# A change to a kernel

A Trainium2 kernel in raw Bass. Each change is traced through the code before it is run; then its result is given, and at the end why.

## The inputs

From the reference program:

~~~python
D_MODEL = 1024
BATCH = 1
SEQ = 512
DEPTH = 1
CHUNK = 64
Q_BLOCK = 128
DSA_WIDTH = D_MODEL // 2
DSA_HEAD_DIM = 64
DSA_HEADS = DSA_WIDTH // DSA_HEAD_DIM
IDX_HEADS = 8
IDX_DIM = 64
TOPK_MAX = 256
HG_WIDTH = D_MODEL - DSA_WIDTH
HG_DK = 128
HG_HEADS = HG_WIDTH // HG_DK
HG_DV = HG_WIDTH // HG_HEADS
D_FF = ((8 * D_MODEL // 3 + 255) // 256) * 256
ALPHA = (2.0 * DEPTH) ** 0.25
BETA = (8.0 * DEPTH) ** -0.25
LN_EPS = 1e-5
RMS_EPS = 1e-6
SPLIT_SIZES = (DSA_WIDTH, DSA_WIDTH, DSA_WIDTH, IDX_HEADS * IDX_DIM, IDX_DIM, IDX_HEADS,
               HG_HEADS * HG_DK, HG_HEADS * HG_DK, HG_WIDTH, HG_WIDTH)
D_PROJ = sum(SPLIT_SIZES)
kernel_name = "hybrid_dsa_hgrn2_deepnorm_block"
_drawn_inputs = setup_inputs
def setup_inputs(seed: int = 0) -> dict:
    key = jax.random.key(seed)
    keys = jax.random.split(key, 16)
    f32 = jnp.float32
    x = jax.random.normal(keys[0], (BATCH, SEQ, D_MODEL), f32)
    col_scale = []
    for j, s in enumerate(SPLIT_SIZES):
        col_scale.append(jnp.full((s,), BETA if j in (2, 8) else 1.0, f32))
    col_scale = jnp.concatenate(col_scale)
    w_in = jax.random.normal(keys[1], (DEPTH, D_MODEL, D_PROJ), f32) * (D_MODEL ** -0.5) * col_scale
    w_out = jax.random.normal(keys[2], (DEPTH, D_MODEL, D_MODEL), f32) * (D_MODEL ** -0.5) * BETA
    hg_lb_logits = 0.1 * jax.random.normal(keys[3], (DEPTH + 1, HG_HEADS * HG_DK), f32)
    hg_norm_g = 1.0 + 0.02 * jax.random.normal(keys[4], (DEPTH, HG_WIDTH), f32)
    ln1_g = 1.0 + 0.02 * jax.random.normal(keys[5], (DEPTH, D_MODEL), f32)
    ln1_b = 0.02 * jax.random.normal(keys[6], (DEPTH, D_MODEL), f32)
    w_gate = jax.random.normal(keys[7], (DEPTH, D_MODEL, D_FF), f32) * (D_MODEL ** -0.5) * BETA
    w_up = jax.random.normal(keys[8], (DEPTH, D_MODEL, D_FF), f32) * (D_MODEL ** -0.5) * BETA
    w_down = jax.random.normal(keys[9], (DEPTH, D_FF, D_MODEL), f32) * (D_FF ** -0.5) * BETA
    ln2_g = 1.0 + 0.02 * jax.random.normal(keys[10], (DEPTH, D_MODEL), f32)
    ln2_b = 0.02 * jax.random.normal(keys[11], (DEPTH, D_MODEL), f32)
    return {"x": x, "w_in": w_in, "w_out": w_out, "hg_lb_logits": hg_lb_logits,
            "hg_norm_g": hg_norm_g, "ln1_g": ln1_g, "ln1_b": ln1_b, "w_gate": w_gate,
            "w_up": w_up, "w_down": w_down, "ln2_g": ln2_g, "ln2_b": ln2_b}
def setup_inputs(seed=0):
    import zlib
    import numpy as np
    out = dict(_drawn_inputs(seed))
    spreads = {}
    factors = {'hg_lb_logits': 3.249,
     'hg_norm_g': 8.0,
     'ln1_g': 2.694,
     'ln1_b': 2.732,
     'ln2_g': 2.921,
     'ln2_b': 2.83}
    for name, (base, spread) in spreads.items():
        noise = np.random.default_rng([zlib.crc32(name.encode()), seed]).standard_normal(out[name].shape)
        drawn = base * np.exp(spread * noise) if base else spread * noise
        out[name] = __import__('jax').numpy.asarray(drawn.astype(out[name].dtype))
    for name, factor in factors.items():
        out[name] = (out[name] * factor).astype(out[name].dtype)
    return out
~~~

## The kernel

This version passes the check below. Parts that the changes do not touch are left out, as marked.

~~~python
from contextlib import ExitStack
import concourse.bass as bass
from concourse import mybir
F32 = mybir.dt.float32
F32R = mybir.dt.float32r
I32 = mybir.dt.int32
ALU = mybir.AluOpType
ACT = mybir.ActivationFunctionType
P = 128
SEQ, D = 512, 1024
TILES = SEQ // P
KT = D // P
HEADS, DH = 8, 64
TOPK = 128
HG = 4
CH = 64
NCH = SEQ // CH
FF = 2816
FT = FF // P
ALPHA = 2.0 ** 0.25
LN_EPS, RMS_EPS = 1e-5, 1e-6
IDX_SCALE = (64 ** -0.5) * (8 ** -0.5)
NEG = -3.0e38
TAKEN = -3.4e38
FAR = -1.0e30
LEVELS = [32, 16, 8, 4, 2, 1]
IN_SLABS = [("iq", 1536, 256), ("iq", 1792, 256), ("ik", 2048, 72),
# ... lines 28 to 31 left out
N_IN = len(IN_SLABS)
OUT_SLABS = [(4, 0), (0, 0), (4, 1), (0, 1)]
W0 = N_IN
G0 = W0 + len(OUT_SLABS)
NPAIR = FT // 2
D0 = G0 + 2 * NPAIR
DOWN_ROWS = [(half, f) for half in range(2) for f in range(FT)]
NDOWN = len(DOWN_ROWS) // 4
UNITS = [(n, u, kind) for n, (kind, _, w) in enumerate(IN_SLABS) for u in range(2 if w == 256 else 1)]
NU = len(UNITS)
FIRST = {kind: min(j for j, v in enumerate(UNITS) if v[2] == kind) for _, _, kind in UNITS}
INDEX_AT = FIRST["hf"] + 1
TURN_TILES = (3, 2, 1)
SELECT_STEPS = [(r, op, i) for r in range(TOPK // 8) for op in ("max", "take") for i in TURN_TILES]
SELECT_A_UNIT = 4
DIAG_AT = 14
LEVEL_AT = [15 + 2 * l for l in range(len(LEVELS))]
KD_AT = 29
U_AT = [31, 32]
STEPS = HEADS * TILES
NPROB = 5
def build(nc, x, w_in, w_out, hg_lb_logits, hg_norm_g, ln1_g, ln1_b, w_gate, w_up, w_down,
          ln2_g, ln2_b, out):
    x_d = x.rearrange("a (i p) d -> p (a i) d", p=P)
    out_d = out.rearrange("a (i p) d -> p (a i) d", p=P)
    win_d = w_in.rearrange("a (k p) n -> p (a k) n", p=P)
    wout_d = w_out.rearrange("a (k p) n -> p (a k) n", p=P)
    gate_d = w_gate.rearrange("a (k p) n -> p (a k) n", p=P)
    up_d = w_up.rearrange("a (k p) n -> p (a k) n", p=P)
    down_d = w_down.rearrange("a (f p) n -> p (a f) n", p=P)
    with ExitStack() as ctx:
        def sem(name):
            return ctx.enter_context(nc.semaphore(name))
        top = [16512]
        def at(name, shape, dt, offset):
            return nc.alloc_sbuf_tensor_at(name, shape, dt, offset=offset)
        def keep(name, shape, dt=F32):
            size = 4
            for s in shape[1:]:
                size *= s
            t = at(name, shape, dt, top[0])
            top[0] += (size + 31) // 32 * 32
            assert top[0] <= 229344, (name, top[0])
            return t
        ctx.enter_context(nc.sbuf_tensor("arena", [P, 52000], F32))
        ident = keep("ident", [P, P])
        mean_w = keep("mean_w", [P, P])
# ... lines 79 to 93 left out
        rinv = keep("rinv", [P, STEPS])
# ... lines 95 to 100 left out
        eps_rms = keep("eps_rms", [P, 1])
# ... lines 102 to 106 left out
        zone = top[0]
# ... lines 108 to 111 left out
        GT = keep("GT", [P, HG, SEQ])
        kkT = keep("kkT", [P, HG, SEQ])
        hgT = keep("hgT", [P, HG, SEQ])
        AT = keep("AT", [P, HG * TILES, P])
        kdN = keep("kdN", [P, HG * TILES, P])
        sq = keep("sq", [P, HG, SEQ])
        qT = keep("qT", [P, 4, SEQ])
        kT = keep("kT", [P, 4, SEQ])
# ... lines 120 to 124 left out
        probs = keep("probs", [P, NPROB, SEQ])
        o = zone + 16384
        iqT = at("iqT", [P, 4, SEQ], F32, o)
        ikT = at("ikT", [P, SEQ], F32, o + 8192)
        rel = at("rel", [P, 2, SEQ], F32, o + 10240)
        iwT = at("iwT", [P, SEQ], F32, o + 14336)
        state = at("state", [P, HG, NCH - 1, P], F32, o)
        probsT = at("probsT", [P, 2, TILES, SEQ], F32, zone + 32768)
        oT = at("oT", [P, HG, SEQ], F32, zone + 65536)
        vtmp = at("vtmp", [P, 2, SEQ], F32, zone + 73728)
        x_in = at("x_in", [P, TILES, D], F32, zone + 81920)
        x1 = at("x1", [P, TILES, D], F32, zone)
        g1 = at("g1", [P, D], F32, o)
        b1 = at("b1", [P, D], F32, o + 4096)
        g2 = at("g2", [P, D], F32, o + 8192)
# ... lines 140 to 148 left out
        ps = ctx.enter_context(nc.psum_tensor("ps", [P, 8, 512], F32))
# ... lines 150 to 156 left out
        unit_done, unit_out = sem("unit_done"), sem("unit_out")
        vturn, vturn_out = sem("vturn"), sem("vturn_out")
        iw_turned, iw_ready = sem("iw_turned"), sem("iw_ready")
        idx_done, rel_done, acc_done = sem("idx_done"), sem("rel_done"), sem("acc_done")
        topk_step, mask_ready = sem("topk_step"), sem("mask_ready")
        qk_done, biased, masked = sem("qk_done"), sem("biased"), sem("masked")
        exp_done, rinv_done, normed = sem("exp_done"), sem("rinv_done"), sem("normed")
        pT_done, pT_out = sem("pT_done"), sem("pT_out")
        pv_done, a_hi_done, a_lo_done = sem("pv_done"), sem("a_hi_done"), sem("a_lo_done")
        lb_step, lb_exp = sem("lb_step"), sem("lb_exp")
        f_done, kk_done, ln_done, G_done = sem("f_done"), sem("kk_done"), sem("ln_done"), sem("G_done")
        hg_scaled = sem("hg_scaled")
        A_clear, A_step = sem("A_clear"), sem("A_step")
# ... lines 170 to 175 left out
        o_ps, o_out, sq_done, ms_ps, rms_ln, rms_done = (
            sem(s) for s in ("o_ps", "o_out", "sq_done", "ms_ps", "rms_ln", "rms_done"))
# ... lines 178 to 188 left out
        def size_of(n):
            return KT * IN_SLABS[n][2] if n < N_IN else 2048
        def wait_used(eng, n):
            if n < N_IN:
                eng.wait_ge(unit_done, sum(1 for m, _, _ in UNITS if m <= n))
            elif n < G0 - 1:
                eng.wait_ge(out_used, n - W0 + 1)
            elif n < G0:
                eng.wait_ge(mix_done, TILES)
            elif n < D0:
                eng.wait_ge(ff_ps, 2 * (n - G0) + 2)
            else:
                eng.wait_ge(down_used, n - D0 + 1)
        def sc(i):
            return score[:, SC0[i]:SC0[i] + P * (i + 1)]
        def runs(q):
            half, f = DOWN_ROWS[4 * q]
            a = min(4, FT - f)
            return [((0, a), (f, f + a))] + ([((a, 4), (0, 4 - a))] if a < 4 else [])
        @block.sync
        def _(sp):
            def load(n, parts):
                if n >= 2:
                    sp.wait_ge(lo_done, n - 1)
                for dst, src in parts:
                    sp.dma_start(dst, src).then_inc(raw_loaded[n % 2], 16)
            def load_in(n):
                _, c, w = IN_SLABS[n]
                load(n, [(raw[:, n % 2, 0:KT * w].rearrange("p (k n) -> p k n", k=KT), win_d[:, :, c:c + w])])
            def load_out(q):
                k0, half = OUT_SLABS[q]
                load(W0 + q, [(raw[:, (W0 + q) % 2, :].rearrange("p (k n) -> p k n", k=4),
                               wout_d[:, k0:k0 + 4, half * 512:half * 512 + 512])])
# ... lines 222 to 226 left out
            load_out(1)
            sp.wait_ge(o_ps, HG)
            for i in range(TILES):
                sp.dma_start(x1[:, i, :], x_d[:, i, :]).then_inc(x1_loaded[i], 16)
# ... lines 231 to 252 left out
        def _(pe):
            mm, turn = nc.tensor.matmul, nc.tensor.transpose
            def three(o, a_hi, a_lo, b_hi, b_lo, first, end):
                mm(o, a_hi, b_hi, start=first, stop=False)
                mm(o, a_hi, b_lo, start=False, stop=False)
                return mm(o, a_lo, b_hi, start=False, stop=end)
# ... lines 259 to 269 left out
            def product(o, slab, u, m, w, end_sem, wait_x=None):
                for kt in range(KT):
                    if wait_x is not None:
                        pe.wait_ge(wait_x, kt + 1)
                    c = kt * w + u * P
                    last = three(o, w_hi[:, slab, c:c + m], w_lo[:, slab, c:c + m], xT_hi[:, kt, :], xT_lo[:, kt, :],
                                 kt == 0, kt == KT - 1)
                last.then_inc(end_sem, 1)
            def unit(j):
                n, u, kind = UNITS[j]
                w = IN_SLABS[n][2]
                m = min(w, P)
                if u == 0:
                    pe.wait_ge(lo_done, n + 1)
                if j >= 2:
                    pe.wait_ge(unit_out, j - 1)
                product(ps[0:m, j % 2, :], n % 2, u, m, w, unit_done, xT_lo_done if j == 0 else None)
            def turn_v(t):
                pe.wait_ge(unit_out, (FIRST["hi"] + t if t < 4 else FIRST["dv"] + t - 4) + 1)
                if t >= 2:
                    pe.wait_ge(vturn_out, t - 1)
                for i in range(TILES):
                    last = turn(ps[:, 4 + t % 2, i * P:(i + 1) * P], vtmp[:, t % 2, i * P:(i + 1) * P], ident[:])
                last.then_inc(vturn, 1)
            def index():
                pe.wait_ge(unit_out, FIRST["ik"] + 1)
                for i in range(TILES):
                    last = turn(ps[:, 4, i * 8:i * 8 + 8], iwT[0:8, i * P:(i + 1) * P], ident[0:8, 0:8])
                last.then_inc(iw_turned, 1)
                for j in range(HEADS * len(TURN_TILES)):
                    h, i = j // 3, TURN_TILES[j % 3]
                    a = 64 * (h % 2)
                    if j >= 2:
                        pe.wait_ge(rel_done, j - 1)
                    mm(ps[:, 2 + j % 2, 0:P * (i + 1)], iqT[a:a + 64, h // 2, i * P:(i + 1) * P],
                       ikT[a:a + 64, 0:P * (i + 1)], start=True, stop=True).then_inc(idx_done, 1)
            def pair(t, p):
                return t[:, p // 4, (p % 4) * P:(p % 4 + 1) * P]
            def diagonal():
                pe.wait_ge(unit_out, FIRST["hq"] + HG)
                pe.wait_ge(kk_done, HG)
                pe.wait_ge(rel_done, HEADS * len(TURN_TILES))
                for p in range(HG * TILES):
                    bank = (6, 7, 2, 3)[p // 4]
                    last = mm(ps[:, bank, (p % 4) * P:(p % 4 + 1) * P], pair(kkT, p), pair(hqT, p),
                              start=(p % 4 == 0), stop=(p % 4 == 3), skip_group_check=True)
                    if p % 4 == 3:
                        last.then_inc(diag_ps, 1)
            def level(l):
                m = LEVELS[l]
                pe.wait_ge(lev_mul, 2 * (l + 1))
                pe.wait_ge(A_step, 4 + 2 * l)
                for p in range(HG * TILES):
                    X = pair(E1 if l % 2 else E0, p)
                    second = X.rearrange("p (b t) -> p b t", t=2 * m)[:, :, m:2 * m]
                    o = ps[:, 2 + p // 8, (p % 8) * CH:(p % 8 + 1) * CH].rearrange("p (b t) -> p b t", t=m)
                    last = mm(o, X, second, start=(p % 8 == 0), stop=(p % 8 == 7), skip_group_check=True)
                    if p % 8 == 7:
                        last.then_inc(lev_ps, 1)
            def turn_kd():
                pe.wait_ge(kd_mul, 1)
                pe.wait_ge(A_step, 4 + 2 * len(LEVELS))
                for p in range(HG * TILES):
                    bank = (6, 7, 2, 3)[p // 4]
                    last = turn(ps[:, bank, (p % 4) * P:(p % 4 + 1) * P], pair(kkT, p), ident[:])
                    if p % 4 == 3:
                        last.then_inc(kd_ps, 1)
            def chunk_sums(h0):
                pe.wait_ge(kd_out, HG)
                if h0:
                    pe.wait_ge(state_step, 2 * (NCH - 1))
                pe.wait_ge(vturn_out, HG)
                for h in (h0, h0 + 1):
                    for c in range(NCH - 1):
                        b, f = CH * (c % 2), (c // 2) * P
                        last = mm(ps[:, (2, 6)[h % 2] + c % 2, f:f + P], kdN[b:b + CH, 4 * h + c // 2, :],
                                  hvN[b:b + CH, c // 2, h * P:(h + 1) * P], start=(c < 2), stop=(c >= NCH - 3),
                                  skip_group_check=True)
                last.then_inc(U_ps, 1)
            def outputs():
                pe.wait_ge(qg_mul, 1)
                pe.wait_ge(vturn_out, 2 * HG)
                pe.wait_ge(state_step, 4 * (NCH - 1))
                for h in range(HG):
                    bank = 4 + h
                    for p in range(TILES):
                        mm(ps[:, bank, p * P:(p + 1) * P], hvN[:, p, h * P:(h + 1) * P], AT[:, 4 * h + p, :],
                           start=(p == 0), stop=False, skip_group_check=True)
                    for c in range(1, NCH):
                        last = mm(ps[:, bank, c * CH:(c + 1) * CH], state[:, h, c - 1, :], hqT[:, h, c * CH:(c + 1) * CH],
                                  start=False, stop=(c == NCH - 1), skip_group_check=True)
                    last.then_inc(o_ps, 1)
            for j in range(NU):
                unit(j)
# ... lines 364 to 371 left out
                if j in LEVEL_AT:
                    level(LEVEL_AT.index(j))
                if j == KD_AT:
                    turn_kd()
                if j in U_AT:
                    chunk_sums(2 * U_AT.index(j))
            turn_v(2 * HG - 1)
            outputs()
            pe.wait_ge(unit_out, NU)
            for h in range(HG):
                pe.wait_ge(sq_done, h + 1)
                mm(ps[:, h, :], mean_w[:], sq[:, h, :], start=True, stop=True).then_inc(ms_ps, 1)
            def qk(a):
                h, i = a // 4, a % 4
                b = 64 * (h % 2)
                if a == 0:
                    pe.wait_ge(sq_done, HG)
                    pe.wait_ge(o_out, HG)
                if a >= 2:
                    pe.wait_ge(biased, a - 1)
                mm(ps[:, 4 + a % 2, 0:P * (i + 1)], qT[b:b + 64, h // 2, i * P:(i + 1) * P],
                   kT[b:b + 64, h // 2, 0:P * (i + 1)], start=True, stop=True).then_inc(qk_done, 1)
            def turn_p(a):
                i = a % 4
                pe.wait_ge(normed, a + 1)
                if a >= 2:
                    pe.wait_ge(pT_out, a - 1)
                for j in range(i + 1):
                    last = turn(ps[:, 6 + a % 2, j * P:(j + 1) * P], probs[:, a % NPROB, j * P:(j + 1) * P], ident[:])
                last.then_inc(pT_done, 1)
            def pv(h):
                pe.wait_ge(pT_out, 4 * h + 4)
                g, b = h // 2, 64 * (h % 2)
                if h == 0:
                    pe.wait_ge(rms_ln, HG)
                if h >= 4:
                    pe.wait_ge(a_lo_done, g - 1)
                for j in range(TILES):
                    last = mm(ps[b:b + 64, 2 + g % 2, j * P:SEQ], vN[:, j, h * DH:(h + 1) * DH],
                              probsT[:, h % 2, j, j * P:SEQ], start=(j == 0), stop=(j == TILES - 1))
                last.then_inc(pv_done, 1)
            for s in range(STEPS + 7):
                if s < STEPS:
                    qk(s)
                if 0 <= s - 3 < STEPS:
                    turn_p(s - 3)
                if s - 8 >= 0 and (s - 8) % 4 == 0 and (s - 8) // 4 < HEADS - 1:
                    pv((s - 8) // 4)
            def mix(q):
                n = W0 + q
                k0, half = OUT_SLABS[q]
                pe.wait_ge(lo_done, n + 1)
                order = [(kk, i) for kk in range(4) for i in range(TILES)]
                if q == 3:
                    order = [(kk, i) for i in range(TILES) for kk in range(4)]
                for kk, i in order:
                    c, r = slice(i * P, (i + 1) * P), slice(kk * 512, (kk + 1) * 512)
                    last = three(ps[:, (4 if half == 0 else 0) + i, :], xT_hi[:, k0 + kk, c], xT_lo[:, k0 + kk, c],
                                 w_hi[:, n % 2, r], w_lo[:, n % 2, r], k0 == 4 and kk == 0, k0 == 0 and kk == 3)
                    if q == 1 and kk == 3 and i < TILES - 1 or q == 3 and kk == 3:
                        last.then_inc(mix_half if q == 1 else mix_done, 1)
                if q < 3:
                    last.then_inc(out_used, 1)
            pe.wait_ge(pT_out, STEPS)
            pe.wait_ge(r_lo, HG)
            mix(0)
            pv(HEADS - 1)
            pe.wait_ge(a_lo_done, 4)
            for q in (1, 2, 3):
                mix(q)
            for i in range(TILES):
                pe.wait_ge(ln_norm, i + 1)
                for kt in range(4):
                    last = turn(ps[:, 4 + kt, i * P:(i + 1) * P], x1n[:, i, kt * P:(kt + 1) * P], ident[:])
# ... lines 446 to 482 left out
        def _(act):
            def cp(o, i, scale=1.0):
                return nc.scalar.activation(o, i, ACT.Copy, scale=scale)
            arrived = [0, 0]
            def split_hi(n):
                arrived[n % 2] += 32 if (n >= D0 and DOWN_ROWS[4 * (n - D0)][1] + 4 > FT) else 16
                act.wait_ge(raw_loaded[n % 2], arrived[n % 2])
                if n >= 2:
                    wait_used(act, n - 2)
                size = size_of(n)
                cp(w_hi[:, n % 2, 0:size], raw[:, n % 2, 0:size]).then_inc(hi_done, 1)
            act.dma_start(small[0:8, :], hg_lb_logits.rearrange("l (h k) -> (l h) k", k=P)).then_inc(small_loaded, 16)
            act.dma_start(small[8:12, :], hg_norm_g.rearrange("a (h v) -> (a h) v", v=P)).then_inc(small_loaded, 16)
# ... lines 496 to 499 left out
            for kt in range(KT):
                act.wait_ge(xT_ps, kt + 1)
                cp(xT_hi[:, kt, :], ps[:, 4 + kt % 4, :]).then_inc(xT_hi_done, 1)
                if kt == 3:
                    split_hi(0)
            split_hi(1)
            def out_of(j):
# ... lines 507 to 525 left out
                elif kind == "hg":
                    nc.scalar.activation(hgT[:, g, :], src, ACT.Silu).then_inc(unit_out, 1)
                elif kind == "dk":
                    cp(kT[:, g, :], src).then_inc(unit_out, 1)
                else:
                    cp(qT[:, g, :], src, DH ** -0.5).then_inc(unit_out, 1)
            def turned_v(t):
                act.wait_ge(vturn, t + 1)
                dst, g = (hvN, t) if t < HG else (vN, t - HG)
                cp(dst[:, :, g * P:(g + 1) * P], ps[:, 4 + t % 2, :].rearrange("p (i f) -> p i f", i=TILES)
                   ).then_inc(vturn_out, 1)
            def relus():
                act.wait_ge(iw_turned, 1)
                cp(iw_n[:].rearrange("p i h -> p (i h)"), ps[:, 4, 0:32], IDX_SCALE).then_inc(iw_ready, 1)
                for j in range(HEADS * len(TURN_TILES)):
                    i = TURN_TILES[j % 3]
                    act.wait_ge(idx_done, j + 1)
                    if j >= 2:
                        act.wait_ge(acc_done, j - 1)
                    nc.scalar.activation(rel[:, j % 2, 0:P * (i + 1)], ps[:, 2 + j % 2, 0:P * (i + 1)],
                                         ACT.Relu).then_inc(rel_done, 1)
            def level_exp(l):
                e = E1 if l % 2 else E0
                act.wait_ge(lev_sub, 2 * (l + 1))
                nc.scalar.activation(e[:], e[:], ACT.Exp).then_inc(lev_exp, 1)
            def late_exps(part):
                if part == 0:
                    nc.scalar.activation(chunk_decay[:], GT[:].rearrange("p h (c t) -> p h c t", t=CH)[:, :, :, CH - 1],
                                         ACT.Exp).then_inc(cd_exp, 1)
                    act.wait_ge(kd_sub, 1)
                    nc.scalar.activation(E0[:], E0[:], ACT.Exp).then_inc(kd_exp, 1)
                else:
                    act.wait_ge(lev_ps, 2 * len(LEVELS))
                    nc.scalar.activation(E1[:], GT[:], ACT.Exp).then_inc(qg_exp, 1)
            def kd_turned():
                for h in range(HG):
                    act.wait_ge(kd_ps, h + 1)
                    cp(kdN[:, 4 * h:4 * h + 4, :], ps[:, (6, 7, 2, 3)[h], :].rearrange("p (a k) -> p a k", k=P)
                       ).then_inc(kd_out, 1)
            for j in range(NU):
# ... lines 566 to 573 left out
                if j == FIRST["hq"]:
                    for g in range(HG):
                        act.wait_ge(kk_done, g + 1)
                        nc.scalar.activation(GT[:, g, :], GT[:, g, :], ACT.Ln).then_inc(ln_done, 1)
                if j == INDEX_AT:
                    relus()
# ... lines 580 to 587 left out
            turned_v(2 * HG - 1)
            for h in range(HG):
                act.wait_ge(o_ps, h + 1)
                if h == 0:
                    act.wait_ge(vturn_out, 2 * HG)
                nc.scalar.activation(sq[:, h, :], ps[:, 4 + h, :], ACT.Square).then_inc(sq_done, 1)
                cp(oT[:, h, :], ps[:, 4 + h, :]).then_inc(o_out, 1)
            for h in range(HG):
                act.wait_ge(ms_ps, h + 1)
                nc.scalar.activation(sq[:, h, :], ps[:, h, :], ACT.Ln, bias=eps_rms[:, 0:1]).then_inc(rms_ln, 1)
                act.wait_ge(rms_ln, h + 1)
                nc.scalar.activation(sq[:, h, :], sq[:, h, :], ACT.Exp, scale=-0.5).then_inc(rms_done, 1)
            def exps(a):
                i = a % 4
                pr = probs[:, a % NPROB, 0:P * (i + 1)]
                act.wait_ge(masked, a + 1)
                nc.scalar.activation(pr, pr, ACT.Exp, bias=nmax[:, a:a + 1], scale=-1.0,
                                     accum_out=rsum[:, a:a + 1]).then_inc(exp_done, 1)
            def turned_p(a):
                h, i = a // 4, a % 4
                act.wait_ge(pT_done, a + 1)
                if a == 0:
                    act.wait_ge(qg_exp, 1)
                if h >= 2 and i == 0:
                    act.wait_ge(pv_done, h - 1)
                cp(probsT[:, h % 2, 0:i + 1, i * P:(i + 1) * P],
                   ps[:, 6 + a % 2, 0:P * (i + 1)].rearrange("p (j q) -> p j q", q=P)).then_inc(pT_out, 1)
            def a_high(g):
                act.wait_ge(pv_done, 2 * g + 2)
                cp(xT_hi[:, g, :], ps[:, 2 + g % 2, :]).then_inc(a_hi_done, 1)
            def r_high(h):
                act.wait_ge(r_b, h + 1)
                cp(xT_hi[:, 4 + h, :], hgT[:, h, :]).then_inc(r_hi, 1)
            for s in range(STEPS + 4):
                if s < STEPS:
                    exps(s)
                if s >= 4:
                    turned_p(s - 4)
                if s in (8, 9, 10, 11):
                    r_high(s - 8)
                if s - 16 in (0, 8, 16):
                    a_high((s - 16) // 8)
            a_high(3)
            split_hi(W0 + 2)
            split_hi(W0 + 3)
            split_hi(G0)
            def root(s, i):
                k = s * TILES + i
                act.wait_ge(ln_step, 2 * k + 2)
                nc.scalar.activation(spread[:, k:k + 1], moments[:, k, 1:2], ACT.Ln, bias=eps_ln[:, 0:1]).then_inc(ln_log, 1)
                act.wait_ge(ln_log, k + 1)
                nc.scalar.activation(spread[:, k:k + 1], spread[:, k:k + 1], ACT.Exp, scale=-0.5).then_inc(ln_inv, 1)
            def normalise(s, i):
                k = s * TILES + i
                act.wait_ge(ln_shift, k + 1)
                dst = x1n if s == 0 else x1
                nc.scalar.activation(dst[:, i, :], x1[:, i, :], ACT.Identity, scale=spread[:, k:k + 1],
                                     bias=shift[:, k:k + 1]).then_inc(ln_norm, 1)
            for i in range(TILES):
                root(0, i)
                normalise(0, i)
            split_hi(G0 + 1)
            for kt in range(KT):
# ... lines 651 to 653 left out
                nc.scalar.activation(x1T_v[:, kt % 2, :], ps[:, 4 + kt if kt < 4 else kt - 4, :], ACT.Identity,
                                     scale=g1_t[:, kt:kt + 1], bias=b1_t[:, kt:kt + 1]).then_inc(x1T_v_done, 1)
            def hidden_hi(q):
                if q >= 2:
                    wait_used(act, D0 + q - 2)
                for c, f in runs(q):
                    last = cp(h_hi[:, q % 2, c[0]:c[1], :], hT[:, f[0]:f[1], :])
                last.then_inc(hs_hi, 1)
# ... lines 662 to 680 left out
        def _(dve):
            V = nc.vector
            def split_lo(n):
                dve.wait_ge(hi_done, n + 1)
                size = size_of(n)
                V.tensor_tensor(w_lo[:, n % 2, 0:size], raw[:, n % 2, 0:size], w_hi[:, n % 2, 0:size].bitcast(F32),
                                ALU.subtract).then_inc(lo_done, 1)
# ... lines 688 to 695 left out
            dve.wait_ge(lb_exp, 1)
            V.tensor_tensor(lb_m[:], lb_e[:, 0, :], lb_e[:, 1, :], ALU.add).then_inc(lb_step, 1)
            dve.wait_ge(lb_step, 3)
            V.reciprocal(lb_m[:], lb_m[:]).then_inc(lb_step, 1)
# ... lines 700 to 730 left out
            def select_keys(count):
                for k in range(selected[0], min(selected[0] + count, len(SELECT_STEPS))):
                    _, op, i = SELECT_STEPS[k]
                    if k >= 3:
                        dve.wait_ge(topk_step, k - 2)
                    if op == "max":
                        V.max(out=top8[:, i, :], in_=sc(i)).then_inc(topk_step, 1)
                    else:
                        V.match_replace(out=sc(i), in_to_replace=top8[:, i, :], in_values=sc(i),
                                        imm_value=TAKEN).then_inc(topk_step, 1)
                selected[0] += count
            def cumulate():
                for g in range(HG):
                    dve.wait_ge(ln_done, g + 1)
                    V.tensor_tensor_scan(out=GT[:, g, :], data0=keep_state[:], data1=GT[:, g, :], initial=0.0,
                                         op0=ALU.mult, op1=ALU.add).then_inc(G_done, 1)
            def keep_diagonal():
                dve.wait_ge(A_clear, 1)
                for h in range(HG):
                    dve.wait_ge(diag_ps, h + 1)
                    V.copy_predicated(out=AT[:, 4 * h:4 * h + 4, :],
                                      mask=ident[:].bitcast(I32).unsqueeze(1).broadcast_to([P, 4, P]),
                                      data=ps[:, (6, 7, 2, 3)[h], :].rearrange("p (a t) -> p a t", t=P)).then_inc(A_step, 1)
            def keep_level(l):
                m = LEVELS[l]
                for b in range(2):
                    dve.wait_ge(lev_ps, 2 * l + b + 1)
                    dve.wait_ge(A_step, 4 if l == 0 else 3 + 2 * l + b)
                    dst = AT[:, 8 * b:8 * b + 8, :].rearrange("p a (b t) -> p a b t", t=2 * m)[:, :, :, m:2 * m]
                    msk = level_mask[:, l, :].rearrange("p (b t) -> p b t", t=m).unsqueeze(1).broadcast_to([P, 8, CH // m, m])
                    src = ps[:, 2 + b, :].rearrange("p (a b t) -> p a b t", a=8, t=m)
                    V.copy_predicated(out=dst, mask=msk, data=src).then_inc(A_step, 1)
            def states(h0):
# ... lines 764 to 768 left out
                for c in range(NCH - 1):
                    for h in (h0, h0 + 1):
                        U = ps[:, (2, 6)[h % 2] + c % 2, (c // 2) * P:(c // 2 + 1) * P]
# ... lines 772 to 800 left out
            for i in TURN_TILES:
                V.tensor_scalar(mask[:, M0[i]:M0[i] + P * (i + 1)], sc(i), TAKEN, FAR, ALU.not_equal,
                                ALU.mult).then_inc(mask_ready, 1)
            dve.wait_ge(mask_ready, 5)
            def bias(a):
                h, i = a // 4, a % 4
                n = P * (i + 1)
                pr = probs[:, a % NPROB, 0:n]
                dve.wait_ge(qk_done, a + 1)
                if a >= NPROB:
                    dve.wait_ge(pT_done, a - NPROB + 1)
                V.scalar_tensor_tensor(out=pr, in0=dist[:, 384 - P * i:384 - P * i + n], scalar=-(2.0 ** -(h + 1)),
                                       in1=ps[:, 4 + a % 2, 0:n], op0=ALU.mult, op1=ALU.add).then_inc(biased, 1)
                dve.wait_ge(biased, a + 1)
                V.tensor_tensor_reduce(out=pr, in0=pr, in1=mask[:, M0[i]:M0[i] + n], scale=-1.0, scalar=3.0e38,
                                       op0=ALU.add, op1=ALU.min, accum_out=nmax[:, a:a + 1]).then_inc(masked, 1)
            def inverse(a):
                dve.wait_ge(exp_done, a + 1)
                V.reciprocal(rinv[:, a:a + 1], rsum[:, a:a + 1]).then_inc(rinv_done, 1)
            def a_low(g):
                dve.wait_ge(a_hi_done, g + 1)
                V.tensor_tensor(xT_lo[:, g, :], ps[:, 2 + g % 2, :], xT_hi[:, g, :].bitcast(F32),
                                ALU.subtract).then_inc(a_lo_done, 1)
            def r_low(h):
                dve.wait_ge(r_hi, h + 1)
                V.tensor_tensor(xT_lo[:, 4 + h, :], hgT[:, h, :], xT_hi[:, 4 + h, :].bitcast(F32),
                                ALU.subtract).then_inc(r_lo, 1)
            def gate_r(h):
                dve.wait_ge(rms_done, h + 1)
                dve.wait_ge(o_out, h + 1)
                V.tensor_tensor(oT[:, h, :], oT[:, h, :], sq[:, h, :], ALU.mult).then_inc(r_a, 1)
                dve.wait_ge(r_a, h + 1)
                dve.wait_ge(hg_scaled, h + 1)
                V.tensor_tensor(hgT[:, h, :], oT[:, h, :], hgT[:, h, :], ALU.mult).then_inc(r_b, 1)
            for s in range(STEPS + 2):
                if s < STEPS:
                    bias(s)
                if s >= 2:
                    inverse(s - 2)
                if s in (4, 5, 6, 7):
                    gate_r(s - 4)
                if s in (10, 11, 12, 13):
                    r_low(s - 10)
                if s - 18 in (0, 8):
                    a_low((s - 18) // 8)
            a_low(2)
            a_low(3)
            split_lo(W0 + 2)
            split_lo(W0 + 3)
            def residual(s, i, half):
                c = slice(half * 512, half * 512 + 512)
                bank = ((4, 0) if s == 0 else (0, 4))[half] + i
                count = (2 * s + half) * TILES + i
                V.scalar_tensor_tensor(out=x1[:, i, c], in0=x1[:, i, c], scalar=ALPHA, in1=ps[:, bank, :],
                                       op0=ALU.mult, op1=ALU.add).then_inc(res_done, 1)
                dve.wait_ge(res_done, count + 1)
                return V.bn_stats(out=stats[:, s * TILES + i, half, :], in_=x1[:, i, c])
            def aggregate(s, i):
                k = s * TILES + i
                dve.wait_ge(ln_step, 2 * k + 1)
                V.bn_aggr(out=moments[:, k, :], in_=stats[:, k, :, :]).then_inc(ln_step, 1)
            def shift_of(s, i):
                k = s * TILES + i
                dve.wait_ge(ln_inv, k + 1)
                V.scalar_tensor_tensor(out=shift[:, k:k + 1], in0=moments[:, k, 0:1], scalar=-1.0,
                                       in1=spread[:, k:k + 1], op0=ALU.mult, op1=ALU.mult).then_inc(ln_shift, 1)
            for i in range(TILES):
                if i < TILES - 1:
# ... lines 869 to 888 left out
            def hidden_lo(q):
                dve.wait_ge(hs_hi, q + 1)
                for c, f in runs(q):
                    last = V.tensor_tensor(h_lo[:, q % 2, c[0]:c[1], :], hT[:, f[0]:f[1], :],
                                           h_hi[:, q % 2, c[0]:c[1], :].bitcast(F32), ALU.subtract)
                last.then_inc(hs_lo, 1)
            for j in range(NPAIR):
# ... lines 896 to 901 left out
                for u in range(2):
                    dve.wait_ge(ff_ps, 4 * j + 3 + u)
                    dve.wait_ge(silu_done, 2 * j + u + 1)
                    V.tensor_tensor(hT[:, 2 * j + u, :], ps[:, (0 if j % 2 else 4) + 2 + u, :], silu_g[:, j % 2, u, :],
                                    ALU.mult).then_inc(h_done, 1)
                split_lo(G0 + 2 * j + 3)
            for q in range(2, NDOWN):
# ... lines 909 to 915 left out
            def scale_g(i):
                dve.wait_ge(ln_norm, TILES + i + 1)
                V.tensor_tensor(x1[:, i, :], x1[:, i, :], g2[:], ALU.mult).then_inc(ln_g, 1)
# ... lines 919 to 930 left out
        def _(pool):
            g = nc.gpsimd
            n = [0]
            def then(ins):
                n[0] += 1
                ins.then_inc(const_step, 1)
                pool.wait_ge(const_step, n[0])
# ... lines 938 to 959 left out
            g.memset(AT[:], 0.0).then_inc(A_clear, 1)
            pool.wait_ge(lb_step, 6)
            for h in range(HG):
                pool.wait_ge(unit_out, FIRST["hf"] + h + 1)
                g.tensor_scalar(GT[:, h, :], kkT[:, h, :], one_lb[:, h:h + 1], lb[:, h:h + 1], ALU.mult,
                                ALU.add).then_inc(f_done, 1)
                pool.wait_ge(f_done, h + 1)
                g.tensor_scalar(kkT[:, h, :], GT[:, h, :], -1.0, 1.0, ALU.mult, ALU.add).then_inc(kk_done, 1)
            def halves(t, m):
                v = t[:].rearrange("p h (b t) -> p (h b) t", t=2 * m)
                return v[:, :, 0:m], v[:, :, m:2 * m]
            def sub(l):
                m = LEVELS[l]
                if l >= 2:
                    pool.wait_ge(lev_ps, 2 * (l - 1))
                G1, G2 = halves(GT, m)
                e1, e2 = halves(E1 if l % 2 else E0, m)
                ref = G1[:, :, m - 1:m].broadcast_to([P, HG * SEQ // (2 * m), m])
                g.tensor_tensor(e1, ref, G1, ALU.subtract).then_inc(lev_sub, 1)
                g.tensor_tensor(e2, G2, ref, ALU.subtract).then_inc(lev_sub, 1)
            def mul(l):
                m = LEVELS[l]
                pool.wait_ge(lev_exp, l + 1)
                e1, e2 = halves(E1 if l % 2 else E0, m)
                k1, _ = halves(kkT, m)
                _, q2 = halves(hqT, m)
                g.tensor_tensor(e1, e1, k1, ALU.mult).then_inc(lev_mul, 1)
                g.tensor_tensor(e2, e2, q2, ALU.mult).then_inc(lev_mul, 1)
            pool.wait_ge(G_done, HG)
            pool.wait_ge(acc_done, 24)
            sub(0)
            sub(1)
            pool.wait_ge(unit_out, FIRST["hq"] + HG)
            for l in range(len(LEVELS)):
                mul(l)
                if l == 3:
                    pool.wait_ge(small_out, 1)
                    for h in range(HG):
                        pool.wait_ge(unit_out, FIRST["hg"] + h + 1)
                        g.tensor_scalar(hgT[:, h, :], hgT[:, h, :], norm_g[:, h:h + 1], None, ALU.mult
                                        ).then_inc(hg_scaled, 1)
                if l + 2 < len(LEVELS):
                    sub(l + 2)
            pool.wait_ge(lev_ps, 2 * (len(LEVELS) - 1))
            Gc = GT[:].rearrange("p h (c t) -> p (h c) t", t=CH)
            g.tensor_tensor(E0[:].rearrange("p h (c t) -> p (h c) t", t=CH),
                            Gc[:, :, CH - 1:CH].broadcast_to([P, HG * NCH, CH]), Gc, ALU.subtract).then_inc(kd_sub, 1)
            pool.wait_ge(kd_exp, 1)
            pool.wait_ge(diag_ps, HG)
            g.tensor_tensor(kkT[:], E0[:], kkT[:], ALU.mult).then_inc(kd_mul, 1)
            pool.wait_ge(qg_exp, 1)
            g.tensor_tensor(hqT[:], E1[:], hqT[:], ALU.mult).then_inc(qg_mul, 1)
            for a in range(STEPS):
                pr = probs[:, a % NPROB, 0:P * (a % 4 + 1)]
                pool.wait_ge(rinv_done, a + 1)
                g.tensor_scalar(pr, pr, rinv[:, a:a + 1], None, ALU.mult).then_inc(normed, 1)
            pool.wait_ge(par_loaded, 64)
            for i in range(TILES):
                pool.wait_ge(ln_norm, i + 1)
                g.tensor_tensor(x1[:, i, :], x1n[:, i, :], g1[:], ALU.mult).then_inc(x1_g, 1)
                pool.wait_ge(x1_g, i + 1)
                g.tensor_tensor(x1[:, i, :], x1[:, i, :], b1[:], ALU.add).then_inc(ln_b, 1)
            for i in range(TILES):
                pool.wait_ge(ln_g, i + 1)
                g.tensor_tensor(x1[:, i, :], x1[:, i, :], b2[:], ALU.add).then_inc(ln_b, 1)
_INS = ["x", "w_in", "w_out", "hg_lb_logits", "hg_norm_g", "ln1_g", "ln1_b", "w_gate", "w_up", "w_down",
        "ln2_g", "ln2_b"]
def kernel(**inputs):
# ... lines 1028 to 1032 left out
    for name in _INS:
        a = np.ascontiguousarray(inputs[name])
        arrays[f"in_{name}"] = a
        args.append(nc.dram_tensor(f"in_{name}", a.shape, mybir.dt.from_np(a.dtype), kind="ExternalInput").ap())
    args.append(nc.dram_tensor("out_y", (1, SEQ, D), F32, kind="ExternalOutput").ap())
# ... lines 1038 to 1040 left out
~~~

## The check

Each version is built for the chip and then run in the instruction-level simulator with its race detector on. The run must end, and the outputs must be finite and agree with the reference within bounds. A version can fail by a data race, a semaphore race, a deadlock, NaN or inf, wrong values, a read of memory that it has not written, or a refusal by the build. The simulator fills memory that was never written with NaN and refuses most reads of bytes that still belong to an earlier tile. The race detector takes semaphore waits and drains, with what follows from them, as order. Queue order serves between TensorE's matmuls and transposes, except in the row-tile case below; on another engine it does not order a compute instruction's write after an earlier compute instruction's read, whatever the distance. It also counts as data races, when nothing orders them, two engines on one PSUM bank and 32-partition quadrant, reads included; two matmuls from different row tiles of one tiling mode into one bank and quadrant; and two Pool instructions in which different Q7 cores both read or both write the same 16 partitions, the cores being counted from each operand's start partition. A wait on an engine's compute instruction covers its earlier compute instructions. Most reads of SBUF or PSUM bytes last written under another tensor's name are refused, padding included.

## Change 1, to the kernel above

~~~diff
--- before.py
+++ after.py
@@ -49,7 +49,9 @@
 KD_AT = 29
 U_AT = [31, 32]
 STEPS = HEADS * TILES
+LAG = 4
 NPROB = 5
+QK_BANKS = (0, 1, 4, 5)
 def build(nc, x, w_in, w_out, hg_lb_logits, hg_norm_g, ln1_g, ln1_b, w_gate, w_up, w_down,
           ln2_g, ln2_b, out):
     x_d = x.rearrange("a (i p) d -> p (a i) d", p=P)
@@ -130,6 +132,7 @@
         iwT = at("iwT", [P, SEQ], F32, o + 14336)
         state = at("state", [P, HG, NCH - 1, P], F32, o)
         probsT = at("probsT", [P, 2, TILES, SEQ], F32, zone + 32768)
+        diag_inv = at("diag_inv", [P, 4, P], F32, zone + 57344)
         oT = at("oT", [P, HG, SEQ], F32, zone + 65536)
         vtmp = at("vtmp", [P, 2, SEQ], F32, zone + 73728)
         x_in = at("x_in", [P, TILES, D], F32, zone + 81920)
@@ -160,7 +163,7 @@
         idx_done, rel_done, acc_done = sem("idx_done"), sem("rel_done"), sem("acc_done")
         topk_step, mask_ready = sem("topk_step"), sem("mask_ready")
         qk_done, biased, masked = sem("qk_done"), sem("biased"), sem("masked")
-        exp_done, rinv_done, normed = sem("exp_done"), sem("rinv_done"), sem("normed")
+        exp_done, rinv_done, diag_ready = sem("exp_done"), sem("rinv_done"), sem("diag_ready")
         pT_done, pT_out = sem("pT_done"), sem("pT_out")
         pv_done, a_hi_done, a_lo_done = sem("pv_done"), sem("a_hi_done"), sem("a_lo_done")
         lb_step, lb_exp = sem("lb_step"), sem("lb_exp")
@@ -375,53 +378,59 @@
                     turn_kd()
                 if j in U_AT:
                     chunk_sums(2 * U_AT.index(j))
-            turn_v(2 * HG - 1)
-            outputs()
-            pe.wait_ge(unit_out, NU)
-            for h in range(HG):
-                pe.wait_ge(sq_done, h + 1)
-                mm(ps[:, h, :], mean_w[:], sq[:, h, :], start=True, stop=True).then_inc(ms_ps, 1)
             def qk(a):
                 h, i = a // 4, a % 4
                 b = 64 * (h % 2)
                 if a == 0:
+                    pe.wait_ge(unit_out, NU)
+                if a == 2:
+                    pe.wait_ge(rms_ln, HG)
+                if a >= 4:
+                    pe.wait_ge(biased, a - 3)
+                mm(ps[:, QK_BANKS[a % 4], 0:P * (i + 1)], qT[b:b + 64, h // 2, i * P:(i + 1) * P],
+                   kT[b:b + 64, h // 2, 0:P * (i + 1)], start=True, stop=True).then_inc(qk_done, 1)
+            def turn_p(a):
+                i = a % 4
+                pe.wait_ge(diag_ready, a + 1)
+                if a == 0:
                     pe.wait_ge(sq_done, HG)
                     pe.wait_ge(o_out, HG)
                 if a >= 2:
-                    pe.wait_ge(biased, a - 1)
-                mm(ps[:, 4 + a % 2, 0:P * (i + 1)], qT[b:b + 64, h // 2, i * P:(i + 1) * P],
-                   kT[b:b + 64, h // 2, 0:P * (i + 1)], start=True, stop=True).then_inc(qk_done, 1)
-            def turn_p(a):
-                i = a % 4
-                pe.wait_ge(normed, a + 1)
-                if a >= 2:
                     pe.wait_ge(pT_out, a - 1)
                 for j in range(i + 1):
-                    last = turn(ps[:, 6 + a % 2, j * P:(j + 1) * P], probs[:, a % NPROB, j * P:(j + 1) * P], ident[:])
+                    last = mm(ps[:, 6 + a % 2, j * P:(j + 1) * P], probs[:, a % NPROB, j * P:(j + 1) * P],
+                              diag_inv[:, a % 4, :], start=(j == 0), stop=(j == i), skip_group_check=True)
                 last.then_inc(pT_done, 1)
             def pv(h):
                 pe.wait_ge(pT_out, 4 * h + 4)
                 g, b = h // 2, 64 * (h % 2)
-                if h == 0:
-                    pe.wait_ge(rms_ln, HG)
                 if h >= 4:
                     pe.wait_ge(a_lo_done, g - 1)
                 for j in range(TILES):
                     last = mm(ps[b:b + 64, 2 + g % 2, j * P:SEQ], vN[:, j, h * DH:(h + 1) * DH],
                               probsT[:, h % 2, j, j * P:SEQ], start=(j == 0), stop=(j == TILES - 1))
                 last.then_inc(pv_done, 1)
-            for s in range(STEPS + 7):
+            turn_v(2 * HG - 1)
+            qk(0)
+            qk(1)
+            outputs()
+            for h in range(HG):
+                pe.wait_ge(sq_done, h + 1)
+                if h >= 2:
+                    pe.wait_ge(o_out, h - 1)
+                mm(ps[:, 2 + h, :], mean_w[:], sq[:, h, :], start=True, stop=True).then_inc(ms_ps, 1)
+            for s in range(2, STEPS + LAG):
                 if s < STEPS:
                     qk(s)
-                if 0 <= s - 3 < STEPS:
-                    turn_p(s - 3)
-                if s - 8 >= 0 and (s - 8) % 4 == 0 and (s - 8) // 4 < HEADS - 1:
-                    pv((s - 8) // 4)
-            def mix(q):
+                if s >= LAG:
+                    turn_p(s - LAG)
+                if s >= LAG + 4 and (s - LAG) % 4 == 0 and (s - LAG) // 4 <= HEADS - 1:
+                    pv((s - LAG) // 4 - 1)
+            def mix(q, rows=range(4)):
                 n = W0 + q
                 k0, half = OUT_SLABS[q]
                 pe.wait_ge(lo_done, n + 1)
-                order = [(kk, i) for kk in range(4) for i in range(TILES)]
+                order = [(kk, i) for kk in rows for i in range(TILES)]
                 if q == 3:
                     order = [(kk, i) for i in range(TILES) for kk in range(4)]
                 for kk, i in order:
@@ -430,12 +439,13 @@
                                  w_hi[:, n % 2, r], w_lo[:, n % 2, r], k0 == 4 and kk == 0, k0 == 0 and kk == 3)
                     if q == 1 and kk == 3 and i < TILES - 1 or q == 3 and kk == 3:
                         last.then_inc(mix_half if q == 1 else mix_done, 1)
-                if q < 3:
+                if q < 3 and rows[-1] == 3:
                     last.then_inc(out_used, 1)
             pe.wait_ge(pT_out, STEPS)
             pe.wait_ge(r_lo, HG)
-            mix(0)
+            mix(0, range(2))
             pv(HEADS - 1)
+            mix(0, range(2, 4))
             pe.wait_ge(a_lo_done, 4)
             for q in (1, 2, 3):
                 mix(q)
@@ -591,10 +601,9 @@
                 if h == 0:
                     act.wait_ge(vturn_out, 2 * HG)
                 nc.scalar.activation(sq[:, h, :], ps[:, 4 + h, :], ACT.Square).then_inc(sq_done, 1)
-                cp(oT[:, h, :], ps[:, 4 + h, :]).then_inc(o_out, 1)
             for h in range(HG):
                 act.wait_ge(ms_ps, h + 1)
-                nc.scalar.activation(sq[:, h, :], ps[:, h, :], ACT.Ln, bias=eps_rms[:, 0:1]).then_inc(rms_ln, 1)
+                nc.scalar.activation(sq[:, h, :], ps[:, 2 + h, :], ACT.Ln, bias=eps_rms[:, 0:1]).then_inc(rms_ln, 1)
                 act.wait_ge(rms_ln, h + 1)
                 nc.scalar.activation(sq[:, h, :], sq[:, h, :], ACT.Exp, scale=-0.5).then_inc(rms_done, 1)
             def exps(a):
@@ -618,15 +627,15 @@
             def r_high(h):
                 act.wait_ge(r_b, h + 1)
                 cp(xT_hi[:, 4 + h, :], hgT[:, h, :]).then_inc(r_hi, 1)
-            for s in range(STEPS + 4):
+            for s in range(STEPS + LAG):
                 if s < STEPS:
                     exps(s)
-                if s >= 4:
-                    turned_p(s - 4)
-                if s in (8, 9, 10, 11):
-                    r_high(s - 8)
-                if s - 16 in (0, 8, 16):
-                    a_high((s - 16) // 8)
+                if s >= LAG:
+                    turned_p(s - LAG)
+                if s in (9, 10, 11, 12):
+                    r_high(s - 9)
+                if s - LAG - 9 in (0, 8, 16):
+                    a_high((s - LAG - 9) // 8)
             a_high(3)
             split_hi(W0 + 2)
             split_hi(W0 + 3)
@@ -810,7 +819,7 @@
                 if a >= NPROB:
                     dve.wait_ge(pT_done, a - NPROB + 1)
                 V.scalar_tensor_tensor(out=pr, in0=dist[:, 384 - P * i:384 - P * i + n], scalar=-(2.0 ** -(h + 1)),
-                                       in1=ps[:, 4 + a % 2, 0:n], op0=ALU.mult, op1=ALU.add).then_inc(biased, 1)
+                                       in1=ps[:, QK_BANKS[a % 4], 0:n], op0=ALU.mult, op1=ALU.add).then_inc(biased, 1)
                 dve.wait_ge(biased, a + 1)
                 V.tensor_tensor_reduce(out=pr, in0=pr, in1=mask[:, M0[i]:M0[i] + n], scale=-1.0, scalar=3.0e38,
                                        op0=ALU.add, op1=ALU.min, accum_out=nmax[:, a:a + 1]).then_inc(masked, 1)
@@ -832,18 +841,21 @@
                 dve.wait_ge(r_a, h + 1)
                 dve.wait_ge(hg_scaled, h + 1)
                 V.tensor_tensor(hgT[:, h, :], oT[:, h, :], hgT[:, h, :], ALU.mult).then_inc(r_b, 1)
-            for s in range(STEPS + 2):
+            bias(0)
+            bias(1)
+            for h in range(HG):
+                dve.wait_ge(o_ps, h + 1)
+                V.tensor_copy(oT[:, h, :], ps[:, 4 + h, :]).then_inc(o_out, 1)
+            for s in range(2, STEPS + 2):
+                inverse(s - 2)
                 if s < STEPS:
                     bias(s)
-                if s >= 2:
-                    inverse(s - 2)
-                if s in (4, 5, 6, 7):
-                    gate_r(s - 4)
-                if s in (10, 11, 12, 13):
-                    r_low(s - 10)
-                if s - 18 in (0, 8):
-                    a_low((s - 18) // 8)
-            a_low(2)
+                if s in (5, 6, 7, 8):
+                    gate_r(s - 5)
+                if s in (11, 12, 13, 14):
+                    r_low(s - 11)
+                if s - LAG - 11 in (0, 8, 16):
+                    a_low((s - LAG - 11) // 8)
             a_low(3)
             split_lo(W0 + 2)
             split_lo(W0 + 3)
@@ -1010,9 +1022,12 @@
             pool.wait_ge(qg_exp, 1)
             g.tensor_tensor(hqT[:], E1[:], hqT[:], ALU.mult).then_inc(qg_mul, 1)
             for a in range(STEPS):
-                pr = probs[:, a % NPROB, 0:P * (a % 4 + 1)]
                 pool.wait_ge(rinv_done, a + 1)
-                g.tensor_scalar(pr, pr, rinv[:, a:a + 1], None, ALU.mult).then_inc(normed, 1)
+                if a == 0:
+                    pool.wait_ge(o_ps, HG)
+                if a >= 4:
+                    pool.wait_ge(pT_done, a - 3)
+                g.tensor_scalar(diag_inv[:, a % 4, :], ident[:], rinv[:, a:a + 1], None, ALU.mult).then_inc(diag_ready, 1)
             pool.wait_ge(par_loaded, 64)
             for i in range(TILES):
                 pool.wait_ge(ln_norm, i + 1)
~~~

### Trace

1. Hunks in order.
   - Constants `LAG = 4`, `QK_BANKS = (0, 1, 4, 5)`.
   - New tensor `diag_inv`, [128,4,128] F32, at zone+57344 (2048 bytes).
   - Semaphore `normed` becomes `diag_ready`.
   - PE: `qk` takes banks 0,1,4,5 with new waits. `turn_p` becomes a matmul by `diag_inv`. `pv(0)` loses its `rms_ln` wait. `qk(0)` and `qk(1)` come before `outputs()`. The mean matmuls go to banks 2..5. Loop lags are new, and `mix(0)` is split around `pv(7)`.
   - ACT: the `oT` copy is removed, `Ln` reads bank 2+h, and lags move.
   - DVE: `bias` reads `QK_BANKS`, the copies into `oT` move here, and the loop is reordered.
   - Pool: writes `diag_inv` from `ident` and `rinv` instead of scaling `probs`.

2. Where does `diag_inv` lie, and is the space free? The lines before `GT` are partly left out, so the tenant of zone+57344 cannot be fully proven. `GT`, `kkT`, `hgT` and `AT` are 8192 bytes each, and `probsT` is at zone+32768. If `GT` starts there, `AT` starts at zone+57344. `AT` is last read by `outputs()`. Pool does `if a == 0: pool.wait_ge(o_ps, HG)` before its first write, and `o_ps` = 4 follows all four heads. The slot is written in full, [128,128], before `turn_p(a)` passes `diag_ready >= a+1`. Reuse at a=4 waits `pT_done >= 1`, which is `turn_p(0)`, the last reader of slot 0. At a=31 it waits 28, which covers `turn_p(27)`, slot 3. Closed on the printed lines.

3. Is the diagonal matmul correct? `mm(o, probs_block, diag_inv)` gives probs_block.T @ diag(rinv). Element [key, query] is probs[query, key] * rinv[query], the same as normalising and then transposing. Both operands are fp32 in SBUF, and the output is PSUM bank 6+a%2. `start=(j == 0)` clears the bank's bits, and later column blocks find clear bits and overwrite. For i=0 there is one block with start and stop. Values hold. `exp_done` reaches PE through `inverse(a)`, `rinv_done` and Pool's `diag_ready`, so `probs` is ready.

4. Early `qk(0)` and `qk(1)`: banks 0 and 1 were the unit banks, `j % 2`. `pe.wait_ge(unit_out, NU)` covers their readers. `bias(0)` waits `qk_done >= 1` and writes `probs` slot 0. The printed placements name no tensor over `probs`; the lines near it are partly left out. `qk(4)`, head 1, row tile 64, bank 0, waits `biased >= 1`, which also orders it after `qk(0)` of another row tile. `qk(31)` waits 28, whose reader of bank 5 is `bias(27)`. Good.

5. The mean matmuls: h=0 and h=1 write banks 2 and 3, last read by DVE in `states`. `outputs` waited `state_step >= 28`. h=2 writes bank 4: `sq_done >= 3` covers ACT's Square of it and `o_out >= 1` covers DVE's copy. h=3 writes bank 5 with `o_out >= 2`. `qk(2)` on bank 4 waits `rms_ln >= 4`, so the `Ln` reads are over. `turn_p(0)` on bank 6 waits `sq_done` 4 and `o_out` 4. PE's writes are ordered after both readers.

6. Are the two readers ordered with each other? ACT runs `act.wait_ge(o_ps, h + 1)` and then `nc.scalar.activation(sq[:, h, :], ps[:, 4 + h, :], ACT.Square)`. DVE now runs `dve.wait_ge(o_ps, h + 1)` and then `V.tensor_copy(oT[:, h, :], ps[:, 4 + h, :]).then_inc(o_out, 1)`. For h=0 both read bank 4, all 128 partitions and 512 columns, once `o_ps` = 1. Before the change ACT alone did both reads.

7. Test for an edge from ACT to DVE. DVE's waits before the copy are those of `bias(0)` and `bias(1)` (`qk_done`, `biased`) and `o_ps`. `qk_done` 2 and `o_ps` 1 come from PE instructions before the mean matmuls. The first PE wait on `sq_done` follows all of `outputs()`, so no `sq_done` value flows into `o_ps`. No DVE wait names `sq_done`.

8. Test for an edge from DVE to ACT. Besides `o_ps`, ACT's only wait in that loop is `vturn_out >= 2 * HG`, which ACT itself increments. No `o_out` wait stands there. The first use of `o_out` is by PE, at the mean matmul for h=2, and it comes back to ACT only as `ms_ps`, after all four Squares. For h=3, bank 7 with `o_ps` = 4, the position is the same. Nothing orders the pair on any of banks 4..7. The Trainium skill's page "PSUM — Partial Sum Buffer" counts ScalarE-read with VectorE-read on one bank and quadrant as a collision, with wrong data, and the check counts reads. This is a PSUM bank conflict. The engines also wake on the same increment, so overlap is natural.

9. Could a deadlock come first? DVE `bias(0)` and `bias(1)` need `qk_done` 2, which precedes `outputs`. `inverse(0)` needs `exps(0)`, which follows ACT's `ms_ps` 4. That needs `o_out` 2, already issued by DVE. At s=5 DVE's `bias(5)` needs `pT_done` 1 from PE s=4, whose `diag_ready` 1 needs only `inverse(0)`. ACT s=4 does `exps(4)`, then `turned_p(0)`. `a_high(0)` at ACT s=13 needs `pv(1)` at PE s=12. `a_low(0)` is at DVE s=15, and `pv(4)` at PE s=24 needs `a_lo_done` 1. `pv(6)` at s=32 needs `a_lo_done` 2, given at DVE s=23. `a_low(2)` at s=31 needs `a_high(2)` at ACT s=29 and `pv(5)` at s=28. No cycle.

10. Remaining places. `mix(0, range(2))` and `mix(0, range(2, 4))` keep kk order. Only the second ends with `rows[-1] == 3`, so `out_used` is counted once. `pv(7)` in between writes bank 3, while `mix(0)` uses 4..7. `pv(0)` on bank 2 is covered by the `rms_ln` wait already made in `qk(2)`. `gate_r` on DVE waits its own `o_out`. Nothing fails here.

11. Weighing: arithmetic, counts and slot reuse hold. The one fault is ACT's Square and DVE's copy reading the same PSUM bank behind the same `o_ps` value, unordered on every schedule and met just after the first head of `outputs()`. The forecast is a data race of the bank-conflict kind.

Verdict before the run: it fails with a data race (chance of passing: 4 in 100).

### Result

The version failed with a data race.

~~~text
PsumBankConflict: PSUM bank conflict (core 0): Activation READ(ps) and the earlier DVE READ(ps) both use PSUM bank 4, partitions 0-31, and nothing orders them: the earlier instruction is DVE instruction #219 and engine Activation is only synchronized with DVE instructions through #209.
Prior Instruction I-4790 : DVE TensorCopy wait:S[o_ps]>=1 out=[dt.float32@oT_100_set:[[2048, 128], [1, 512]]] in=[dt.float32@ps_set+2048:[[4096, 128], [1, 512]]]  update:S[o_out]++1
Current Instruction I-3891 : ACT Activation wait:S[vturn_out]>=8 out=[dt.float32@sq_86_set:[[2048, 128], [1, 512]]] in=[dt.float32@ps_set+2048:[[4096, 128], [1, 512]], 0, 1, 0] func=ActivationFunctionType.Square  update:S[sq_done]++1
~~~

## Trying a fix

Steps 6 to 8 found this: on bank 4, ACT's Square (I-3891) and DVE's copy #219 (I-4790, `o_ps` >= 1) are unordered, and Activation is synchronized with DVE only through #209. DVE must wait for `sq_done` before each copy, which covers banks 4 to 7.

~~~diff
--- before.py
+++ after.py
@@ -846,4 +846,5 @@
             for h in range(HG):
                 dve.wait_ge(o_ps, h + 1)
+                dve.wait_ge(sq_done, h + 1)
                 V.tensor_copy(oT[:, h, :], ps[:, 4 + h, :]).then_inc(o_out, 1)
             for s in range(2, STEPS + 2):
~~~

`sq_done` = h + 1 means the Square of head h has finished, so each DVE read of bank 4 + h follows ACT's. The Squares wait only for `o_ps` and ACT's own `vturn_out`, neither of which needs these copies, so no cycle forms. PE still waits for both readers before it reuses a bank. The remaining risk is a fault in the new lags, or in a left-out placement over `probs`, that this stop hid. Chance of passing: 86 in 100.

The patched version passed the check.

The run confirms that the added `sq_done` wait closes the conflict and that no fault stands behind it in the check; the patched version was not run on a chip. The patch cures the fault. It gives up the overlap of Square and copy on the same head, while the copy of one head may still overlap the next head's Square. `dve.wait_ge(o_ps, h + 1)` is now implied by the new wait. The "must" in the try is too strong: a wait by ACT for `o_out` before each Square would order the two reads as well. The lags were not tested alone.

## Why change 1 failed

The rule that decides the case is in the check's text and on the Trainium skill's page "PSUM — Partial Sum Buffer": two engines may not access one bank and quadrant at once, reads included. Before the change, ACT did both reads on its own queue, so there was no second engine.

By that page a chip is harmed when the reads overlap: `PSUM_COLLISION` is raised and colliding readers mostly get wrong data. The overlap is likely, since one increment releases both engines, but it was not run.

The trace in hindsight. The forecast was right, and by the real cause. Steps 6 to 8 decided it.

Step 9 has one false phrase: "whose `diag_ready` 1 needs only `inverse(0)`". Pool also waits `o_ps` at `HG` (4) when a = 0, as step 2 quotes, and sits behind `qg_exp`. PE gives `o_ps`, and ACT gives `qg_exp` after PE's `lev_ps`, both without `pT_done`, so the finding of no cycle stands.

Step 2's tenant of zone+57344 rested on left-out lines and a guess about where `GT` starts; step 4's placement of `probs` and step 5's last reader in `states` also rested on left-out lines. The patched version keeps all of these, so its result settles them and the deadlock question for the check.

To carry over. When one of two reads of a PSUM bank moves to another engine, check that waits, direct or through other engines, order one read after the other's completion wherever the two share a bank and quadrant; a shared wait on the producing matmul does not order them.
